# Two-layer token mixer: RWKV recurrence, softmax attention, output projection, normalisation

A Trainium2 kernel in Tile, and a series of changes to it. Each change is traced through the code, then its result is given.

Each layer projects its input, runs an RWKV recurrence in both directions over ten waves of 128 tokens, runs two kinds of softmax attention, and multiplies the gated result by `wout` before a normalisation. In `rwkv`, `wave_pre` to `wave_merge` prepare later waves while `wave_chain` steps the state through the three `X` tiles, and `out_load` and `out_block` finish blocks of tokens. TensorE does the matmuls and transposes into PSUM, two slots of tag "pp" serving most of them in `rwkv`; VectorE, ScalarE and GpSimd do the elementwise work, and DMAs pass data through DRAM tiles. Tile derives waits from the recorded accesses and grants the slots of one tag in the order of the code's first writes. `follow` and `behind` only add NoSync edges that steer the order of scheduling.

## The inputs

The reference program's inputs, by name, type and shape:

~~~text
x: float32 [1, 1024, 1024]
c: float32 [1, 1024]
ctx: float32 [1, 256, 1024]
c_ctx: float32 [1024]
w_mod: float32 [2, 1024, 3072]
b_mod: float32 [2, 3072]
w_in: float32 [2, 1024, 3712]
w_out: float32 [2, 1024, 1024]
rwkv_conv: float32 [2, 3, 1280]
decay_w0: float32 [2, 2, 384]
decay_w2: float32 [2, 2, 32, 384]
iclr_a0: float32 [2, 2, 384]
iclr_a2: float32 [2, 2, 32, 384]
rwkv_k_k: float32 [2, 384]
rwkv_k_a: float32 [2, 384]
rwkv_r_k: float32 [2, 6, 64]
rwkv_gn_g: float32 [2, 384]
rwkv_gn_b: float32 [2, 384]
gqa_q_norm: float32 [2, 64]
gqa_k_norm: float32 [2, 64]
na_rpb: float32 [2, 4, 15, 31]
ln_g: float32 [2, 1024]
ln_b: float32 [2, 1024]
~~~

## The kernel

This version passes the check below. Parts that the changes do not touch are left out, as marked.

~~~python
from contextlib import ExitStack
import numpy as np
import concourse.bass as bass
import concourse.tile as tile
from concourse import mybir
F32 = mybir.dt.float32
F32R = mybir.dt.float32r
AF = mybir.ActivationFunctionType
ALU = mybir.AluOpType
AX = mybir.AxisListType
PSUM = bass.MemoryType.PSUM
DRAM = bass.MemoryType.DRAM
D = 1024
T = 1280
TC = 256
TL = 1024
DEPTH = 2
NM = 29
KT = 8
BLK = ((0, 256), (256, 512), (768, 512))
GAP = ((0, 256), (257, 512), (769, 512))
LN_EPS = 1e-5
RMS_EPS = 1e-6
GN_EPS = 64e-5
ALPHA = float((2 * DEPTH) ** 0.25)
EM05 = float(np.exp(-0.5))
CH = 32
M_R, M_K, M_V, M_DA, M_RG = (0, 1, 2), (3, 4, 5), (6, 7, 8), 9, (10, 11, 12)
M_AQ, M_AK, M_AV, M_AG = (13, 14, 15), 16, 17, (18, 19, 20)
M_NQ, M_NK, M_NV, M_NG = (21, 22), (23, 24), (25, 26), (27, 28)
PC_W, PC_KK, PC_KA, PC_RK, PC_GG, PC_GB, PC_A0, PC_QN, PC_KN, PC_LG, PC_LB, NPC = (
    0, 30, 33, 36, 39, 42, 45, 51, 52, 53, 61, 69)
def grouped(t, out=False):
    return t.rearrange("p (g r c) -> p r g c" if out else "p (r g c) -> p r g c", g=8, c=8)
def body(tc, a):
    nc = tc.nc
    st = ExitStack()
    const = st.enter_context(tc.tile_pool(name="const", bufs=1))
    dram = st.enter_context(tc.tile_pool(name="dram", bufs=1, space=DRAM))
    def cload(name, shape, eng):
        t = const.tile(shape, F32, tag="c_" + name, name="c_" + name)
# ... lines 42 to 46 left out
    pp = const.tile([128, DEPTH, NPC], F32, tag="pp", name="pp")
    nc.gpsimd.dma_start(out=pp, in_=a["pp"].rearrange("l p n -> p l n"))
    bmod = const.tile([128, DEPTH, 24], F32, tag="bmod", name="bmod")
    nc.gpsimd.dma_start(out=bmod, in_=a["bmod"].rearrange("l p n -> p l n"))
    nhalf = const.tile([128, 1], F32, tag="nhalf", name="nhalf")
    nc.vector.memset(nhalf, -0.5)
    eps = const.tile([128, 4], F32, tag="eps", name="eps")
    for i, e in enumerate((64 * RMS_EPS, RMS_EPS, GN_EPS, LN_EPS / ALPHA ** 2)):
        nc.vector.memset(eps[:, i:i + 1], e)
    dp = const.tile([128, DEPTH, 16], F32, tag="dp", name="dp")
# ... lines 57 to 61 left out
    sg = const.tile([128, KT, 2], F32, tag="sg", name="sg")
# ... lines 63 to 65 left out
    mods = [const.tile([128, 24, 2], F32, tag=f"mod{l}", name=f"mod{l}") for l in range(DEPTH)]
    def mod_load(pool, l, g, k):
        wt = pool.tile([128, 1024], F32, tag="wm", name="wm")
# ... lines 69 to 75 left out
    def mod_spread(groups, pool, psum):
        todo = [(l, g, k) for l, g in groups for k in range(KT)]
        acc = pool.tile([128, 256], F32, tag="am", name="am")
        silu32 = pool.tile([128, KT, 32], F32, tag="silu32", name="silu32")
# ... lines 80 to 83 left out
        for i, (l, g, k) in enumerate(todo):
            pm = psum.tile([128, 512], F32, tag="st", name="pmod")
# ... lines 86 to 95 left out
            if k == KT - 1:
                pt = psum.tile([128, 512], F32, tag="st", name="pt")[:, 0:16].rearrange("p (m j) -> p m j", j=2)
# ... lines 98 to 102 left out
    def dt_(name, shape, dt=F32):
        return dram.tile(shape, dt, tag=name, name=name)
# ... lines 105 to 118 left out
    def open_h(l):
        s1 = ExitStack()
        hp = s1.enter_context(tc.tile_pool(name=f"h{l}", bufs=1, side="right", reuse_waits="tile"))
        hhi = hp.tile([128, KT, T], F32R, tag="hhi", name="hhi")
        hlo = hp.tile([128, KT, T], F32R, tag="hlo", name="hlo")
# ... lines 124 to 133 left out
    def load_weights(l, wp, m, bufs):
# ... lines 135 to 137 left out
        for i in range(2):
            wf = wp.tile([128, nk, 128], F32, tag="wf", name="wf", bufs=2 if bufs > 3 else 1)
            nc.sync.dma_start(out=wf, in_=src[:, nk * i:nk * (i + 1)])
            wh = wp.tile([128, nk, 128], F32R, tag="wh", name="wh", bufs=bufs)
            wl = wp.tile([128, nk, 128], F32R, tag="wl", name="wl", bufs=bufs)
# ... lines 143 to 146 left out
    def first_weights(l, later=False):
        sw = ExitStack()
        wp = sw.enter_context(tc.tile_pool(name=f"w{l}", bufs=2, reuse_waits="tile"))
# ... lines 150 to 154 left out
    def layer_proj(l, hd, fw, lay, mid):
# ... lines 156 to 160 left out
        sp = s2.enter_context(tc.tile_pool(name=f"s{l}", bufs=2, reuse_waits="tile"))
        lay.update(lowrank(l, const, s2.enter_context(tc.tile_pool(name=f"aw{l}", bufs=1, reuse_waits="tile"))))
        aw = lay["aw"]
        op_ = s1.enter_context(tc.tile_pool(name=f"o{l}", bufs=2, side="right", reuse_waits="tile"))
        pj = s1.enter_context(tc.tile_pool(name=f"pj{l}", bufs=3, space=PSUM, side="right"))
        sq_ = ExitStack()
        pq = sq_.enter_context(tc.tile_pool(name=f"pq{l}", bufs=4, space=PSUM))
        def load_w(m):
            return load_weights(l, wps[-1], m, 5 if len(wps) == 1 else 3)
        def block(w, b, evac, pool=None):
            t0, n = BLK[b]
            ps = pj.tile([128, 512], F32, tag="pj", name="pj") if pool is None else pool.tile([128, 512], F32, tag="pq", name="pf")
# ... lines 173 to 181 left out
        def conv_raw():
            raw = sp.tile([128, 1283], F32, tag="raw", name="raw")
# ... lines 184 to 189 left out
        def conv(m, raw, tag, blocks=(0, 1, 2)):
            o = sp.tile([128, 1281], F32, tag=tag, name=tag)
# ... lines 192 to 215 left out
        for i in range(4):
            stg = sp.tile([128, T], F32, tag=("kkh", "rv")[i % 2], name="stg", bufs=1)
            for j in range(3):
                nc.sync.dma_start(out=stg[32 * j:32 * j + 32, :], in_=dd_d[32 * i:32 * i + 32, :])
            if i < 2:
                d = sp.tile([98, T], F32R, tag="v", name="zstk")
                nc.vector.memset(stg[96:98, :], 1.0)
                nc.scalar.copy(d, stg[0:98, :])
            else:
                d = sp.tile([96, T], F32R, tag=f"astk{i}", name="astk", bufs=1)
# ... lines 226 to 230 left out
        for c in range(3):
            k = conv_proj(M_K[c], "k") if c else conv(M_K[0], first[1][2][0], "k")
            kkh = sp.tile([128, 1281], F32, tag="kkh", name="kkh", bufs=1)
# ... lines 234 to 236 left out
            rv = sp.tile([128, 1281], F32, tag="rv", name="rv", bufs=1)
            nc.gpsimd.memset(rv[:, 256:257], 1.0)
            for b in allb:
                t0, n = GAP[b]
                ps = pq.tile([128, 512], F32, tag="pq", name="ps")
# ... lines 242 to 249 left out
            for b in allb:
                t0, n = GAP[b]
                u0 = BLK[b][0]
                p1 = sp.tile([128, 512], F32, tag="p1", name="p1", bufs=3)
                p2 = sp.tile([128, 512], F32, tag="p2", name="p2")
# ... lines 255 to 257 left out
                for d in range(2):
                    ps = pq.tile([128, 512], F32, tag="pq", name="psa")
                    nc.tensor.matmul(out=ps[:, :n], lhsT=aw[d][0:96, 128 * c:128 * c + 128], rhs=astk[d][:, u0:u0 + n], start=True, stop=True)
                    th = sp.tile([128, 512], F32, tag=f"th{d}", name="th")
                    nc.scalar.activation(out=th[:, :n], in_=ps[:, :n], func=AF.Tanh, scale=0.5, bias=dp[:, l, 6 + 3 * d + c:7 + 3 * d + c])
                    kd = sp.tile([128, 512], F32, tag=f"kd{d}", name="kd")
# ... lines 264 to 274 left out
            for g in range(3):
                tts = range(4 * g, min(4 * g + 4, 10))
                pt = pq.tile([128, 4, 128], F32, tag="pq", name="pt")
# ... lines 278 to 280 left out
                vt = sp.tile([128, 4, 128], F32, tag="vt", name="vt")
# ... lines 282 to 285 left out
            for b, p1 in bonus:
                t0, n = GAP[b]
                u0 = BLK[b][0]
                p2 = sp.tile([128, 512], F32, tag="p2", name="p2")
                ps = pq.tile([128, 512], F32, tag="pq", name="psb")
# ... lines 291 to 295 left out
        sp = s3.enter_context(tc.tile_pool(name=f"t{l}", bufs=2, reuse_waits="tile"))
        rope = []
        def qk_proj(m, gcol, e, sc, dst, blocks):
            raw = sp.tile([128, T], F32, tag="qr", name="qr")
            sq = sp.tile([128, T], F32, tag="sq", name="sq")
# ... lines 301 to 306 left out
            for b in blocks:
                t0, n = BLK[b]
                ps = pq.tile([128, 512], F32, tag="pq", name="psn")
# ... lines 310 to 313 left out
            if not rope:
                for nm in ("cos", "sin"):
                    rope.append(sp.tile([128, TL], F32, tag=nm, name=nm, bufs=1))
                    nc.sync.dma_start(out=rope[-1], in_=a[nm])
            cos, sin = rope
            rot = sp.tile([128, TL], F32, tag="rot", name="rot")
# ... lines 320 to 331 left out
        def n_proj(m, scale, dst, blocks):
            def ev(b, ps):
                t0, n = BLK[b]
                o = op_.tile([128, 512], F32, tag="o", name="o")
# ... lines 336 to 338 left out
        def g_proj(m, dst, blocks):
            def ev(b, ps):
                t0, n = BLK[b]
                o = op_.tile([128, 512], F32, tag="o", name="o")
# ... lines 343 to 346 left out
        def pair(dst, i):
            return dst[2 * i:2 * i + 2].rearrange("h d t -> (h d) t")
# ... lines 349 to 352 left out
        wvh = sp.tile([128, KT, 384], F32R, tag="wvh", name="wvh", bufs=1)
        wvl = sp.tile([128, KT, 384], F32R, tag="wvl", name="wvl", bufs=1)
        for g in range(KT):
            wf = wps[-1].tile([128, 384], F32, tag="wf", name="wf", bufs=2)
# ... lines 357 to 361 left out
        for tt in range(10):
            tsl = slice(128 * tt, 128 * tt + 128)
            ps = pj.tile([128, 384], F32, tag="pj", name="pv")
# ... lines 365 to 368 left out
            o = op_.tile([128, 384], F32, tag="o", name="ov")
# ... lines 370 to 382 left out
        wps.append(s1.enter_context(tc.tile_pool(name=f"v{l}", bufs=2, side="right", reuse_waits="tile")))
# ... lines 384 to 390 left out
    def h_first(hd):
        sw, wp, load = first_weights(0, later=True)
        with ExitStack() as es:
            wq = es.enter_context(tc.tile_pool(name="wm", bufs=3, reuse_waits="tile"))
            xp = es.enter_context(tc.tile_pool(name="xs", bufs=3, reuse_waits="tile"))
            es.enter_context(tc.tile_pool(name="pn", bufs=4, space=PSUM))
            pm = es.enter_context(tc.tile_pool(name="pm", bufs=1, space=PSUM))
            silu32 = xp.tile([128, KT, 32], F32, tag="silu32", name="silu32", bufs=1)
            nc.gpsimd.memset(silu32, 0.0)
            nc.vector.tensor_copy(silu32[:, :, 0:2], silu)
            sel = xp.tile([128, 2], F32, tag="sel", name="sel", bufs=1)
# ... lines 402 to 404 left out
            for m in range(KT):
                wt = wq.tile([128, KT, 256], F32, tag="wt", name="wt")
                nc.sync.dma_start(out=wt, in_=a["wm0"][m])
                x = xp.tile([128, T], F32, tag="x", name="x")
# ... lines 409 to 411 left out
                ps = pm.tile([128, 512], F32, tag="pm", name="pm")
# ... lines 413 to 415 left out
                rows = xp.tile([128, 256], F32, tag="rows", name="rows", bufs=2)
# ... lines 417 to 422 left out
                tmp = xp.tile([128, T], F32, tag="xm", name="xm", bufs=2)
# ... lines 424 to 430 left out
    def lowrank(l, pool, apool):
        zw = [pool.tile([98, 384], F32R, tag=f"zw{d}", name=f"zw{d}") for d in range(2)]
        aw = [apool.tile([96, 384], F32R, tag=f"aw{d}", name=f"aw{d}") for d in range(2)]
        with tc.tile_pool(name=f"lr{l}", bufs=2) as lp:
            for dst, src, w0 in ((zw, "w2", 1), (aw, "a2", 0)):
                for d in range(2):
                    s = lp.tile([98, 384], F32, tag="s", name="s")
# ... lines 438 to 448 left out
    def follow(ins, prev):
        tc.add_manual_dep(ins.ins, prev.ins.name, mybir.DependencyInfo(mybir.DependencyClass.NoSync, mybir.DependencyReason.DATA), reason="order")
    QSA = ((32 * 3, 32 * 1), (32 * 2, 32 * 0))
    QV = ((32 * 2, 32 * 0), (32 * 3, 32 * 1))
    NW = T // 128
# ... lines 454 to 457 left out
    def rwkv(l, lay):
        last = l == DEPTH - 1
        es = ExitStack()
        rp = es.enter_context(tc.tile_pool(name=f"rw{l}", bufs=1, reuse_waits="tile"))
        r2 = es.enter_context(tc.tile_pool(name=f"rx{l}", bufs=1, reuse_waits="tile"))
        r3 = es.enter_context(tc.tile_pool(name=f"ry{l}", bufs=1, reuse_waits="tile"))
        pb = es.enter_context(tc.tile_pool(name=f"pb{l}", bufs=1, space=PSUM))
        pa = es.enter_context(tc.tile_pool(name=f"pa{l}", bufs=2, space=PSUM))
        bank = pb.tile([128, 512], F32, tag="ch", name="ch")
# ... lines 467 to 469 left out
        tri = rp.tile([128, 2, 128], F32, tag="tri", name="tri")
        nc.sync.dma_start(out=tri, in_=a["tri"])
        msk = rp.tile([128, 2, 64], F32, tag="msk", name="msk")
        nc.sync.dma_start(out=msk, in_=a["msk"])
        omk = rp.tile([128, 32], F32, tag="omk", name="omk")
        nc.sync.dma_start(out=omk, in_=a["omk"])
        G = [rp.tile([128, 4, 3, 2, 64], F32, tag=f"G{i}", name=f"G{i}") for i in range(6)]
        S = [rp.tile([128, 4, 3, 2, 64], F32, tag=f"S{i}", name=f"S{i}") for i in range(4)]
# ... lines 478 to 481 left out
        NX = 3
        X = [rp.tile([128, 2, 3, 2, 64], F32, tag=f"X{i}", name=f"X{i}") for i in range(NX)]
        nc.gpsimd.memset(X[0], 0.0)
        lin = rp.tile([128, 16, 16], F32, tag="lin", name="lin")
# ... lines 486 to 488 left out
        mark = {}
        def behind(ins, eng):
            if eng in mark:
                follow(ins, mark[eng])
        def wave_pre(w):
            dc = r2.tile([128, 2, 4, 3], F32, tag="dc", name="dc", bufs=4)
            prep[w] = dict(dc=dc, d=[], g=[])
            for d in range(2):
                t0 = 128 * wave_block(w, d)
                need_r = not (last and t0 < TC)
                ld = {}
                for nm, ix in (("r", 0), ("kk", 1), ("kd", 2 + d), ("bd", 4 + d)):
                    if nm == "r" and not need_r:
                        continue
                    t = r3.tile([128, 3, 128], F32, tag="ld" + nm, name="ld" + nm, bufs=2 if nm == "r" else 1)
                    nc.sync.dma_start(out=t, in_=rw_d[ix, :, :, t0:t0 + 128].rearrange("c p t -> p c t"))
                    ld[nm] = t
                ps = pa.tile([128, 384], F32, tag="pp", name="psz")
                zs = r2.tile([98, 128], F32R, tag="zs", name="zs")
                nc.gpsimd.dma_start(out=zs, in_=zs_d[d, :, t0:t0 + 128])
                nc.tensor.matmul(out=ps, lhsT=zs, rhs=zw[d], start=True, stop=True)
                th = r3.tile([128, 384], F32, tag="th", name="th")
                nc.scalar.activation(out=th, in_=ps, func=AF.Tanh, scale=0.5)
                nc.vector.tensor_scalar(out=th, in0=th, scalar1=1.0, scalar2=None, op0=ALU.add)
                cu = pa.tile([128, 3, 4, 32], F32, tag="pp", name="pcu")
                for c in range(3):
                    nc.tensor.matmul(out=cu[:, c], lhsT=th[:, 128 * c:128 * c + 128], rhs=tri[:, d], start=True, stop=True)
                lp = r3.tile([128, 3, 4, 33], F32, tag="lp", name="lp")
                iv = r3.tile([128, 3, 4, 32], F32, tag="iv", name="iv")
                o = 1 - d
                nc.gpsimd.memset(lp[:, :, :, 32 * d:32 * d + 1], 1.0)
                nc.scalar.activation(out=lp[:, :, :, o:o + 32], in_=cu, func=AF.Exp, scale=-0.5 * EM05)
                nc.scalar.activation(out=iv, in_=cu, func=AF.Exp, scale=0.5 * EM05)
                nc.scalar.copy(dc[:, d], lp[:, :, :, 32 * o:32 * o + 1].rearrange("p c j o -> p (j o) c"))
                kb = r2.tile([128, 3, 4, 64], F32, tag="kb", name="kb", bufs=2)
                v4 = lambda t: t.rearrange("p c (j t) -> p c j t", t=32)
                nc.vector.tensor_tensor(out=kb[:, :, :, 32 * d:32 * d + 32], in0=v4(ld["kd"]), in1=iv, op=ALU.mult)
                nc.gpsimd.tensor_tensor(out=kb[:, :, :, 32 - 32 * d:64 - 32 * d], in0=v4(ld["bd"]), in1=iv, op=ALU.mult)
                g = G[(2 * w + d) % 6]
                for p in range(2):
                    rs_ = slice(64 * p, 64 * p + 64)
                    gv = g[rs_, :, :, p, :].rearrange("q j c f -> q c j f")
                    nc.gpsimd.memset(g[64 - 64 * p:128 - 64 * p, :, :, p, 0:64 if need_r else 32], 0.0)
                    nc.gpsimd.tensor_tensor(out=gv[:, :, :, 0:32], in0=v4(ld["kk"])[rs_], in1=lp[rs_, :, :, d:d + 32], op=ALU.mult)
                    if need_r:
                        nc.gpsimd.tensor_tensor(out=gv[:, :, :, 32:64], in0=v4(ld["r"])[rs_], in1=lp[rs_, :, :, o:o + 32], op=ALU.mult)
                prep[w]["g"].append(g)
                prep[w]["d"].append((kb, 64 if need_r else 32))
        def wave_low(w):
            for d in range(2):
                for p in range(2):
                    q = QSA[d][p]
                    nc.sync.dma_start(out=ls_d[w % 2, q:q + 32], in_=prep[w]["g"][d][q:q + 32, :, :, p, 0:32])
            for d in range(2):
                for p in range(2):
                    q = QSA[d][p]
                    for b in range(2):
                        ln = 64 * d + 24 * (1 - p) + 12 * b
                        nc.sync.dma_start(out=lin[ln:ln + 12], in_=ls_d[w % 2, q + 16 * b:q + 16 * b + 16, :, :, 16 * b:16 * b + 16].rearrange("i j c t -> (j c) i t"))
        def wave_gram(w):
            for d in range(2):
                g, kb = prep[w]["g"][d], prep[w]["d"][d][0]
                nr = prep[w]["d"][d][1]
                for h in range(2):
                    gt = pa.tile([128, 3, 2, 64], F32, tag="pp", name="gt")
                    for c in range(3):
                        for i in range(2):
                            nc.tensor.matmul(out=gt[64 * i:64 * i + 64, c, :, :nr], lhsT=kb[:, c, 2 * h + i, :], rhs=g[:, 2 * h + i, c, :, :nr],
                                             start=True, stop=True, tile_position=(0, 64 * i))
                    for i in range(2):
                        rs_ = slice(64 * i, 64 * i + 64)
                        for p in range(2):
                            nc.vector.tensor_tensor(out=g[64 - 64 * p:128 - 64 * p, 2 * h + i, :, p, :nr], in0=gt[rs_, :, p, :nr],
                                                    in1=msk[rs_, d, :nr].unsqueeze(1).to_broadcast([64, 3, nr]), op=ALU.mult)
        def wave_kt(w):
            prep[w]["s"] = S[2 * w % 4:2 * w % 4 + 2]
            for d in range(2):
                g, kb = prep[w]["s"][d], prep[w]["d"][d][0]
                for h in range(2):
                    kt = pa.tile([128, 3, 128], F32, tag="pp", name="kt")
                    for c in range(3):
                        nc.tensor.transpose(kt[:, c, :], kb[:, c, 2 * h:2 * h + 2, :].rearrange("q j f -> q (j f)"), ident)
                    for p in range(2):
                        os_ = slice(64 - 64 * p, 128 - 64 * p)
                        for j in range(2):
                            nc.scalar.copy(g[os_, 2 * h + j, :, p, :], kt[64 * j:64 * j + 64, :, 64 * p:64 * p + 64])
        def wave_inv(w):
            nn = r2.tile([128, 16, 16], F32, tag="nn", name="nn")
            behind(nc.vector.tensor_copy(nn[0:64], lin[0:64].rearrange("p i t -> p t i")), "v")
            behind(nc.vector.tensor_copy(nn[64:128], lin[64:128]), "v")
            e = r2.tile([128, 16, 16], F32, tag="e", name="e")
            nc.gpsimd.memset(e, 0.0)
            nc.gpsimd.memset(e.rearrange("p i t -> p (i t)")[:, 0:256:17], 1.0)
            tmp_ = r2.tile([128, 64], F32, tag="tmp", name="tmp")
            for j in range(15):
                n = 15 - j
                tmp = tmp_[:, 0:n * (j + 1)].rearrange("p (n k) -> p n k", k=j + 1)
                nc.vector.tensor_tensor(out=tmp, in0=nn[:, j + 1:, j:j + 1].to_broadcast([128, n, j + 1]),
                                        in1=e[:, j:j + 1, :j + 1].to_broadcast([128, n, j + 1]), op=ALU.mult)
                nc.vector.tensor_tensor(out=e[:, j + 1:, :j + 1], in0=e[:, j + 1:, :j + 1], in1=tmp, op=ALU.subtract)
            ee = r2.tile([128, 16, 2, 16], F32, tag="nn", name="ee")
            for d in range(2):
                ls_ = slice(64 * d, 64 * d + 64)
                nc.vector.tensor_copy(ee[ls_, :, 1 - d, :], e[ls_].rearrange("p i t -> p t i"))
                nc.scalar.copy(ee[ls_, :, d, :], e[ls_])
            for d in range(2):
                for p in range(2):
                    q = QSA[d][p]
                    for b in range(2):
                        ln = 64 * d + 24 * (1 - p) + 12 * b
                        nc.sync.dma_start(
                            out=inv_d[w % 2, q + 16 * b:q + 16 * b + 16, :, :, 16 * b:16 * b + 16].rearrange("i x c t -> c (i x) t"),
                            in_=ee[ln:ln + 12].rearrange("p i x t -> p (i x) t"))
            di = r2.tile([128, 2, 4, 3, 32], F32, tag="di", name="di")
            nc.sync.dma_start(out=di.rearrange("p x j c t -> p x (j c) t"), in_=inv_d[w % 2])
            prep[w]["di"] = di
        def wave_merge(w):
            gs, di = prep[w]["g"], prep[w]["di"]
            po = di[:, 0]
            tt = r2.tile([128, 4, 3, 32], F32, tag="tt", name="tt", bufs=2)
            for x_, lhs in enumerate((None, po)):
                mg = pa.tile([128, 4, 3, 32], F32, tag="pp", name="mg")
                for j in range(4):
                    for c in range(3):
                        for d in range(2):
                            for p in range(2):
                                q = QSA[d][p]
                                nc.tensor.matmul(out=mg[q:q + 32, j, c, :], lhsT=(gs[d][q:q + 32, j, c, p, 0:32] if lhs is None else lhs[q:q + 32, j, c, :]),
                                                 rhs=di[q:q + 32, x_, j, c, :], start=True, stop=True, tile_position=(q, q))
                if lhs is None:
                    nc.vector.tensor_tensor(out=po, in0=mg, in1=omk.unsqueeze(1).unsqueeze(1).to_broadcast([128, 4, 3, 32]), op=ALU.mult)
                else:
                    nc.vector.tensor_tensor(out=tt, in0=mg, in1=di[:, 1], op=ALU.subtract)
            prep[w]["tt"] = tt
        def wave_chain(w):
            pr = prep.pop(w)
            gs, ss, dc, tt = pr["g"], pr["s"], pr["dc"], pr["tt"]
            yst = None
            if not (last and w < 2):
                yst = r2.tile([128, 4, 3, 64], F32, tag="yst", name="yst")
            for j in range(4):
                s = 4 * w + j
                x, xn = X[s % NX], X[(s + 1) % NX]
                jc = (j, 3 - j)
                for d in range(2):
                    t0 = 128 * wave_block(w, d) + 32 * jc[d]
                    for p in range(2):
                        q, qs = QV[d][p], QSA[d][p]
                        nc.sync.dma_start(out=x[q:q + 32, d, :, p, :],
                                          in_=vt_d[t0:t0 + 32, :].rearrange("t (c e v) -> t c e v", c=3, e=2)[:, :, p, :])
                        ms = nc.gpsimd.memset(x[qs:qs + 32, d, :, p, :], 0.0)
                for c in range(3):
                    for d in range(2):
                        for p in range(2):
                            q = QSA[d][p]
                            nc.tensor.matmul(out=rs[q:q + 32, c, :], lhsT=gs[d][:, jc[d], c, p, 0:32], rhs=x[:, d, c, p, :],
                                             start=True, stop=True, tile_position=(0, q))
                rsb = r2.tile([128, 3, 64], F32, tag="rsb", name="rsb")
                nc.scalar.copy(rsb, rs)
                for f in pend:
                    f()
                pend.clear()
                for c in range(3):
                    for d in range(2):
                        for p in range(2):
                            q = QSA[d][p]
                            nc.tensor.matmul(out=sa[q:q + 32, c, :], lhsT=tt[q:q + 32, jc[d], c, :], rhs=rsb[q:q + 32, c, :],
                                             start=True, stop=True, tile_position=(q, q))
                for d in range(2):
                    for p in range(2):
                        q = QSA[d][p]
                        eng = nc.scalar.copy if (d, p) != (1, 1) else nc.vector.tensor_copy
                        eng(x[q:q + 32, d, :, p, :], sa[q:q + 32])
                for d in range(2):
                    for c in range(3):
                        for p in range(2):
                            nc.tensor.matmul(out=z[64 * p:64 * p + 64, d, c, :], lhsT=ss[d][:, jc[d], c, p, :], rhs=x[:, d, c, p, :],
                                             start=True, stop=True, tile_position=(0, 64 * p))
                if s < 4 * NW - 1:
                    for p in range(2):
                        o = slice(64 * p, 64 * p + 64)
                        up = nc.vector.tensor_tensor(out=xn[o, :, :, p, :], in0=z[o], in1=dcj(dc[o, 0, j], j), op=ALU.mult)
                    if j == 1:
                        mark.update(v=up, g=ms)
                if yst is not None:
                    pend.append(lambda j=j, x=x, jc=jc: out_step(w, j, x, jc, gs, yst))
            for f in pend:
                f()
            pend.clear()
        def out_step(w, j, x, jc, gs, yst):
            y = pa.tile([128, 3, 64], F32, tag="pp", name="py")
            for c in range(3):
                for d in range(2):
                    for p in range(2):
                        q = QSA[d][p]
                        nc.tensor.matmul(out=y[q:q + 32, c, :], lhsT=gs[d][:, jc[d], c, p, 32:64], rhs=x[:, d, c, p, :],
                                         start=True, stop=True, tile_position=(0, q))
            nc.scalar.copy(yst[:, j], y)
            if j == 3:
                for d in range(2):
                    for p in range(2):
                        q = QSA[d][p]
                        nc.sync.dma_start(out=y_d[d, 128 * w:128 * w + 128, :][:, 192 * p:192 * p + 192].rearrange("(j t) f -> t j f", t=32),
                                          in_=yst[q:q + 32].rearrange("t j c v -> t j (c v)"))
        def dcj(v, j):
            return bass.AP(tensor=v.tensor, offset=v.offset, ap=[v.ap[0], [21 - 6 * j, 2], [1, 3], [0, 64]])
        hv = lambda t: t.rearrange("p h v -> p (h v)")
        def out_load(b, odd):
            t4 = ("th", "iv") if odd else ("ldkd", "ldbd")
            if odd:
                y, yb = r3.tile([128, 6, 64], F32, tag="ldkk", name="yo", bufs=1), r3.tile([128, 6, 64], F32, tag="lp", name="yo")
            else:
                y, yb = (r3.tile([128, 6, 64], F32, tag="ldr", name="yo", bufs=2) for _ in range(2))
            bv, gt = (r3.tile([128, 3, 128], F32, tag=t, name="go", bufs=1) for t in t4)
            ts_ = slice(128 * b, 128 * b + 128)
            nc.sync.dma_start(out=hv(y), in_=y_d[0, ts_, :])
            for j in range(4):
                st_ = (7 if b < 2 else 47) - 4 * b - j
                nc.sync.dma_start(out=hv(yb)[32 * j:32 * j + 32], in_=y_d[1, 32 * st_:32 * st_ + 32, :])
            nc.sync.dma_start(out=bv, in_=rw_d[6, :, :, ts_].rearrange("c p t -> p c t"))
            nc.sync.dma_start(out=gt, in_=gate_d[0:3, :, ts_].rearrange("c p t -> p c t"))
            return ts_, y, yb, bv, gt
        def out_block(ts_, y, yb, bv, gt):
            behind(nc.gpsimd.tensor_tensor(out=y, in0=y, in1=yb, op=ALU.add), "g")
            sm = r3.tile([128, 2, 6], F32, tag="sm", name="sm")
            behind(nc.vector.tensor_reduce(out=sm[:, 0], in_=y, op=ALU.add, axis=AX.X), "v")
            nc.vector.tensor_scalar(out=sm[:, 0], in0=sm[:, 0], scalar1=-1.0 / 64, scalar2=None, op0=ALU.mult)
            nc.vector.tensor_tensor(out=y, in0=y, in1=sm[:, 0].unsqueeze(2).to_broadcast([128, 6, 64]), op=ALU.add)
            nc.scalar.activation(out=yb, in_=y, func=AF.Square)
            nc.vector.tensor_reduce(out=sm[:, 1], in_=yb, op=ALU.add, axis=AX.X)
            nc.vector.tensor_scalar(out=sm[:, 1], in0=sm[:, 1], scalar1=1.0 / 64, scalar2=GN_EPS, op0=ALU.mult, op1=ALU.add)
            nc.gpsimd.tensor_tensor(out=sm[:, 1], in0=sm[:, 1], in1=nhalf[:, 0:1].to_broadcast([128, 6]), op=ALU.pow)
            nc.vector.tensor_tensor(out=yb.rearrange("p (c e) v -> p e c v", e=2), in0=y.rearrange("p (e c) v -> p e c v", e=2),
                                    in1=sm[:, 1].rearrange("p (e c) -> p e c", e=2).unsqueeze(3).to_broadcast([128, 2, 3, 64]), op=ALU.mult)
            ps = pa.tile([128, 3, 128], F32, tag="pp", name="pso")
            for c in range(3):
                nc.tensor.transpose(ps[:, c], hv(yb)[:, 128 * c:128 * c + 128], ident)
            for c in range(3):
                nc.scalar.activation(out=y.rearrange("p (c e) v -> p c (e v)", e=2)[:, c], in_=ps[:, c], func=AF.Identity,
                                     scale=pp[:, l, PC_GG + c:PC_GG + c + 1], bias=pp[:, l, PC_GB + c:PC_GB + c + 1])
            ybc = y.rearrange("p (c e) v -> p c (e v)", e=2)
            nc.gpsimd.tensor_tensor(out=ybc, in0=ybc, in1=bv, op=ALU.add)
            nc.vector.tensor_tensor(out=ybc, in0=ybc, in1=gt, op=ALU.mult)
            nc.sync.dma_start(out=yg_d[0:3, :, ts_].rearrange("c p t -> p c t"), in_=ybc)
        stages = dict(p=wave_pre, g=wave_gram, l=wave_low, i=wave_inv, k=wave_kt, m=wave_merge)
        waiting, loaded = [], []
        for w in range(-3, NW):
            if w >= 0:
                wave_chain(w)
            for f in loaded:
                out_block(*f)
            loaded = []
            for c in "ikpglm":
                v = w + (2 if c in "ikm" else 3)
                if 0 <= v < NW:
                    stages[c](v)
            waiting += (11 - w, w) if w > 5 else (0, 1) if w == 1 and not last else ()
            for i in range(2 if w > 5 else 1):
                if waiting:
                    loaded.append(out_load(waiting.pop(0), i))
        for f in pend:
            f()
        for f in loaded:
            out_block(*f)
        es.close()
    def attention(l):
        last = l == DEPTH - 1
        lo = TC if last else 0
        es = ExitStack()
        kw = dict(side="right", reuse_waits="tile")
        ap1 = es.enter_context(tc.tile_pool(name=f"at{l}", bufs=1, **kw))
        ap2 = es.enter_context(tc.tile_pool(name=f"au{l}", bufs=2, **kw))
        pst = es.enter_context(tc.tile_pool(name=f"pst{l}", bufs=2, space=PSUM, side="right"))
        py = es.enter_context(tc.tile_pool(name=f"py{l}", bufs=1, space=PSUM, side="right"))
        wn = es.enter_context(tc.tile_pool(name=f"wn{l}", bufs=1, **kw))
        ms = mod_spread(((1, 2),) if last else ((0, 2), (1, 1), (1, 0)), wn, pst)
        onec = ap1.tile([128, 32], F32, tag="onec", name="onec")
        nc.vector.memset(onec, 1.0)
        nl = [0]
        k2s = [ap1.tile([65, T], F32R, tag=f"k2{i}", name=f"k2{i}") for i in range(2)]
        for z in k2s:
            nc.vector.tensor_scalar(out=z[64:65, :], in0=ident[64:65, 0:64].unsqueeze(2).to_broadcast([1, 64, 20]), scalar1=0.0, scalar2=1.0, op0=ALU.mult, op1=ALU.add)
        nk = [0]
        def dup(src, c0=0):
            nl[0] += 1
            sg_ = ap2.tile([128, T], F32, tag="k1", name="stg") if nl[0] == 2 else ap2.tile([128, T], F32, tag="stg", name="stg", bufs=1)
            eng = nc.scalar if nl[0] <= 2 else nc.sync
            for i in range(2):
                eng.dma_start(out=sg_[64 * i:64 * i + 64, c0:], in_=src[:, c0:])
            return sg_
        def load_k(h):
            sg_ = dup(k_d[h])
            k1 = ap2.tile([128, T], F32R, tag="k1", name="k1")
            k2 = k2s[nk[0] % 2]
            nk[0] += 1
            nc.scalar.copy(k1, sg_)
            nc.gpsimd.tensor_tensor(out=k2[0:64, :], in0=sg_[0:64, :], in1=k1[0:64, :], op=ALU.subtract)
            return k1, k2
        def load_q(h):
            sg_ = dup(q_d[h], lo)
            q1 = ap2.tile([128, T], F32R, tag="q1", name="q1")
            q2 = ap2.tile([65, T], F32R, tag="q2", name="q2")
            nc.scalar.copy(q1[:, lo:], sg_[:, lo:])
            nc.scalar.copy(q2[0:64, lo:], q1[0:64, lo:])
            nc.gpsimd.tensor_tensor(out=q1[64:128, lo:], in0=sg_[64:128, lo:], in1=q1[64:128, lo:], op=ALU.subtract)
            return q1, q2
        def load_v(src, col):
            v = ap2.tile([128, 10, 64], F32, tag="v", name="v")
            nc.sync.dma_start(out=v, in_=src[:, :, col:col + 64].rearrange("j p c -> p j c"))
            return v
        def pair_max(q, k, jobs, nq, bias):
            nm = ap2.tile([128, 8], F32, tag="nm", name="nm")
            for i, job in enumerate(jobs):
                q0 = job["q0"]
                for qt in range(nq // 128):
                    qc = q0 + 128 * qt
                    pcs = job["parts"](qt)
                    mx = ap2.tile([128, 4], F32, tag="mx", name="mx", bufs=4)
                    for n_, (c0, o, bcol) in enumerate(pcs):
                        sp_ = pst.tile([128, 512], F32, tag="sm", name="sm", bufs=2)
# ... lines 809 to 817 left out
            for i, job in enumerate(jobs):
                q0 = job["q0"]
                mt = pst.tile([128, 512], F32, tag="sm", name="mt", bufs=2)
# ... lines 821 to 824 left out
        def pair_main(q, k, v, jobs, nq, och, bias, end):
            gt = ap2.tile([128, 512], F32, tag="gt", name="gtl")
# ... lines 827 to 833 left out
            y = py.tile([128, 512], F32, tag="y", name="y")
            acc = [ap2.tile([128, 512], F32, tag=f"acc{i}", name=f"acc{i}", bufs=1) for i in range(2)]
# ... lines 836 to 862 left out
            for g in range(len(jobs[0]["steps"])):
                new = []
                for i, job in enumerate(jobs):
                    tiles = job["steps"][g]
                    sp_ = pst.tile([128, 512], F32, tag="st", name="st")
# ... lines 868 to 874 left out
                    pt = ap2.tile([128, 512], F32, tag=f"pt{i}", name=f"pt{i}", bufs=3)
# ... lines 876 to 898 left out
            ls = pst.tile([128, 512], F32, tag="st", name="ls")
# ... lines 900 to 906 left out
            ys = ap2.tile([128, 512], F32, tag="ys", name="ys")
            nc.scalar.copy(ys[:, :nq], y[:, :nq])
            rl = ap2.tile([128, 256], F32, tag="rl", name="rl")
# ... lines 910 to 913 left out
            def inv():
                tp = pst.tile([128, 4, 128], F32, tag="st", name="tp")
                for x_ in range(nx):
                    nc.tensor.transpose(tp[0:pc, x_, :], rl[:, pc * x_:pc * x_ + pc], ident)
                rc = ap2.tile([128, 2, 4], F32, tag="rc", name="rc")
                nc.vector.reciprocal(rc[0:pc, :nx], tp[0:pc, :nx, 0:128:32])
                rb = ap2.tile([128, 4, 2, 64], F32, tag="rb", name="rb", bufs=1)
# ... lines 921 to 924 left out
            def spread():
                rb = rt.pop()
                tb = pst.tile([128, 4, 128], F32, tag="st", name="tb")
# ... lines 928 to 977 left out
        def na_head(h):
            k, q, v = load_k(2 + h), load_q(6 + h), load_v(vn_d, 64 * h)
            bs = ap2.tile([128, 896], F32, tag="bs", name="bs", bufs=1)
            nc.sync.dma_start(out=bs, in_=a["bs"][l, h])
            bt = ap2.tile([128, 1152], F32, tag="bt", name="bt")
# ... lines 983 to 991 left out
        while True:
# ... lines 993 to 1017 left out
            cur = nxt
            if cur is None:
                break
        for f in tail:
            f()
        for _ in ms:
            pass
        es.close()
    def out_weights(l, es, est):
        w1 = es.enter_context(tc.tile_pool(name=f"ow{l}", bufs=1, reuse_waits="tile"))
        last = l == DEPTH - 1
        w3 = es.enter_context(tc.tile_pool(name=f"oy{l}", bufs=2, reuse_waits="tile")) if last else None
        w0 = est.enter_context(tc.tile_pool(name=f"of{l}", bufs=2 if last else 4, reuse_waits="tile"))
        wh, wl = [], []
        for m in range(8):
            wf = w0.tile([128, KT, 128], F32, tag="wf", name="wf")
            nc.sync.dma_start(out=wf, in_=a["wout"][l, m].rearrange("p (k c) -> p k c", k=KT))
            wh.append(w1.tile([128, KT, 128], F32R, tag=f"wh{m}", name="wh"))
            wl.append(w1.tile([128, KT, 128], F32R, tag=f"wl{m}", name="wl"))
            nc.scalar.copy(wh[m], wf)
            (nc.vector, nc.gpsimd)[m % 2].tensor_tensor(out=wl[m], in0=wf, in1=wh[m], op=ALU.subtract)
        return w1, wh, wl, w3
    def out_proj(l, so, ow, x_src, x_dst, hd):
        es = ExitStack()
        last = l == DEPTH - 1
        w1, wh, wl, w3 = ow
        if w3 is None:
            w3 = so.enter_context(tc.tile_pool(name=f"oy{l}", bufs=2, reuse_waits="tile"))
        pj = [so.enter_context(tc.tile_pool(name=f"oj{l}", bufs=3, space=PSUM))]
        n = 256
        NY = 10
        got = {}
        def fetch(b, ys, ks):
            t0 = 256 * b
            for k in ks:
                yf = w3.tile([128, n], F32, tag="yf", name="yf", bufs=8 if last else 2)
                got[b] = nc.sync.dma_start(out=yf, in_=yg_d[k, :, t0:t0 + n])
                yh = w3.tile([128, n], F32R, tag="yh", name="yh", bufs=NY)
                yl = w3.tile([128, n], F32R, tag="yl", name="yl", bufs=NY)
                nc.scalar.copy(yh, yf)
                nc.gpsimd.tensor_tensor(out=yl, in0=yf, in1=yh, op=ALU.subtract)
                ys.append((yh, yl))
        w2 = es.enter_context(tc.tile_pool(name=f"ox{l}", bufs=2, side="right", reuse_waits="tile"))
        kord = ((6, 7, 3, 0, 1, 2, 4, 5), (6, 7, 5, 0, 1, 2, 3, 4))[l]
        order = [2, 3, 4, 1] + ([] if last else [0])
        ys = []
        fetch(order[0], ys, kord)
        pj.append(es.enter_context(tc.tile_pool(name=f"ok{l}", bufs=4, space=PSUM, side="right")))
        pl = es.enter_context(tc.tile_pool(name=f"ol{l}", bufs=1, space=PSUM, side="right"))
        nb = [0]
        def bank():
            nb[0] += 1
            return pj[0 if (nb[0] - 1) % 7 < 3 else 1].tile([128, 512], F32, tag="pj", name="pj")
        gm = w2.tile([128, KT, 2], F32, tag="gm", name="gm", bufs=1)
        nc.vector.tensor_scalar(out=gm, in0=mods[l][:, 16:24, :], scalar1=0.5 / ALPHA, scalar2=None, op0=ALU.mult)
        ones = w2.tile([128, 128], F32, tag="ones", name="ones", bufs=1)
        nc.vector.memset(ones, 1.0)
        def half(i, ys):
            ps = [bank() for m in range(4)]
            for x_, k in enumerate(kord):
                yh, yl = ys[x_]
                for m in range(4 * i, 4 * i + 4):
                    p_ = ps[m % 4][:, :n]
                    nc.tensor.matmul(out=p_, lhsT=wh[m][:, k], rhs=yh, start=(x_ == 0), stop=False)
                    nc.tensor.matmul(out=p_, lhsT=wh[m][:, k], rhs=yl, start=False, stop=False)
                    nc.tensor.matmul(out=p_, lhsT=wl[m][:, k], rhs=yh, start=False, stop=(x_ == KT - 1))
                yield ps
# ... lines 1085 to 1088 left out
        if not last:
            gb = w2.tile([128, 2, KT, 2], F32, tag="gb", name="gb", bufs=1)
# ... lines 1091 to 1095 left out
        def norm(b, s):
            t0 = 256 * b
            sq = w2.tile([128, KT, n], F32, tag="sq", name="sq", bufs=1)
            mb = w2.tile([128, n], F32, tag="mb", name="mb")
            tot = w2.tile([128, n], F32, tag="tot", name="tot", bufs=1)
# ... lines 1101 to 1104 left out
            pm = pl.tile([128, 2, n], F32, tag="pl", name="pm")
# ... lines 1106 to 1125 left out
        def norm_last(b, s):
            t0 = 256 * b
            sq = w2.tile([128, KT, n], F32, tag="sq", name="sq", bufs=1)
            pm = pl.tile([128, 2, n], F32, tag="pl", name="pm")
# ... lines 1130 to 1135 left out
            mb = w2.tile([128, n], F32, tag="mb", name="mb")
# ... lines 1137 to 1143 left out
            mb = w2.tile([128, n], F32, tag="mb", name="mb")
# ... lines 1145 to 1148 left out
            for ks in parts:
# ... lines 1150 to 1153 left out
                for m in ks:
# ... lines 1155 to 1157 left out
                    else:
                        nc.gpsimd.tensor_scalar(out=s[:, m], in0=s[:, m], scalar1=g_, scalar2=b_, op0=ALU.mult, op1=ALU.add)
                if last:
                    nc.sync.dma_start(out=x_dst[:, kr, o0:o0 + n], in_=s[:, kr])
            if not last:
                nc.gpsimd.dma_start(out=x_dst[:, :, o0:o0 + n], in_=s)
            yield
        nm = iter(())
        for x_, b in enumerate(order):
            s = w2.tile([128, KT, n], F32, tag="s", name="s", bufs=3)
            follow(nc.sync.dma_start(out=s, in_=x_src[:, :, 256 * b:256 * b + n]), got[b])
# ... lines 1169 to 1173 left out
            add(b, 0, ps, s)
            if nxt is not None:
                fetch(nxt, yn, kord[0:NY - KT])
            for k, ps in enumerate(half(1, ys)):
                if k == 4:
# ... lines 1179 to 1201 left out
    with tc.tile_pool(name="zt", bufs=1) as ztp:
        zt = ztp.tile([128, 384], F32, tag="zt", name="zt")
# ... lines 1204 to 1216 left out
def arrays(inp):
# ... lines 1218 to 1239 left out
    o["cos"] = f(np.tile(np.cos(ang), (2, 1)).astype(np.float32))
    o["sin"] = f(np.tile(np.sin(ang) * sgn, (2, 1)).astype(np.float32))
    o["win"] = f(w_in.reshape(DEPTH, KT, 128, NM, 128).transpose(0, 3, 2, 1, 4).reshape(DEPTH, NM, 128, 1024))
    o["wout"] = f(np.asarray(inp["w_out"]).reshape(DEPTH, KT, 128, 8, 128).transpose(0, 3, 2, 1, 4).reshape(DEPTH, 8, 128, 1024))
    def cols(z):
        return np.asarray(z).reshape(DEPTH, -1, 128).transpose(0, 2, 1)
# ... lines 1246 to 1259 left out
    o["msk"] = f(np.stack([np.tile(fw, (4, 1)), np.tile(bw, (4, 1))], 1).astype(np.float32))
# ... lines 1261 to 1269 left out
    rowok = (rr[None, :] >= rs[:, None]) & (rr[None, :] < rs[:, None] + 8)
    def table(q0, nq, k0, nk, q_first):
        qc, kc = (8 * np.arange(g0, g0 + n)[:, None, None] + np.arange(8)[None, None, :] + 0 * rr[None, :, None] for g0, n in ((q0, nq), (k0, nk)))
        qr, kr = (np.broadcast_to(rr[None, :, None], z.shape) for z in (qc, kc))
# ... lines 1274 to 1279 left out
_SHAPE = (128, KT, TL)
def kernel(**inputs):
# ... lines 1282 to 1285 left out
    aps = {n: nc.dram_tensor(n, v.shape, mybir.dt.from_np(v.dtype), kind="ExternalInput").ap() for n, v in arr.items()}
    aps["out"] = nc.dram_tensor("out", _SHAPE, F32, kind="ExternalOutput").ap()
# ... lines 1288 to 1293 left out
~~~

## The check

Each version is built for the chip and then run in the instruction-level simulator with its race detector on. The run must end, and the outputs must be finite and agree with the reference within bounds. A version can fail by a data race (a PSUM bank conflict among them), a semaphore race, a deadlock, NaN or inf, wrong values, a read of memory that it has not written, or a refusal by the build. The simulator fills memory that was never written with NaN and refuses most reads of bytes that still belong to an earlier tile. Tile gives a tile its slot at its first write; tiles of one tag take their slots in the order in which the code first writes them, while other ready work may be reordered; a deadlock over slots is found when the kernel is built.

## Change 1, to the kernel above

~~~diff
--- before.py
+++ after.py
@@ -513,7 +513,7 @@
                 cu = pa.tile([128, 3, 4, 32], F32, tag="pp", name="pcu")
                 for c in range(3):
                     nc.tensor.matmul(out=cu[:, c], lhsT=th[:, 128 * c:128 * c + 128], rhs=tri[:, d], start=True, stop=True)
-                lp = r3.tile([128, 3, 4, 33], F32, tag="lp", name="lp")
+                lp = r2.tile([128, 3, 4, 33], F32, tag="lp", name="lp")
                 iv = r3.tile([128, 3, 4, 32], F32, tag="iv", name="iv")
                 o = 1 - d
                 nc.gpsimd.memset(lp[:, :, :, 32 * d:32 * d + 1], 1.0)
@@ -574,8 +574,8 @@
                             nc.scalar.copy(g[os_, 2 * h + j, :, p, :], kt[64 * j:64 * j + 64, :, 64 * p:64 * p + 64])
         def wave_inv(w):
             nn = r2.tile([128, 16, 16], F32, tag="nn", name="nn")
-            behind(nc.vector.tensor_copy(nn[0:64], lin[0:64].rearrange("p i t -> p t i")), "v")
-            behind(nc.vector.tensor_copy(nn[64:128], lin[64:128]), "v")
+            nc.vector.tensor_copy(nn[0:64], lin[0:64].rearrange("p i t -> p t i"))
+            nc.vector.tensor_copy(nn[64:128], lin[64:128])
             e = r2.tile([128, 16, 16], F32, tag="e", name="e")
             nc.gpsimd.memset(e, 0.0)
             nc.gpsimd.memset(e.rearrange("p i t -> p (i t)")[:, 0:256:17], 1.0)
~~~

The change allocates `lp` in `wave_pre` from pool `r2` instead of `r3`, leaving `out_load`'s `yb` on the `r3` tag "lp", and drops `behind` from both `nn` copies in `wave_inv`. Two things are to be checked: whether `rp`, `r2` and `r3` fit in SBUF with a "lp" slot in each of the latter two, and whether tracked dependencies alone order the `nn` copies against every access to `lin`.

`lp` is [128, 3, 4, 33] F32, 1,584 bytes per partition, and `out_load`'s `yb` is [128, 6, 64], 1,536 bytes. They shared one `r3` slot; now `r2` gains a slot for the 1,584 bytes of `lp` and the `r3` slot shrinks to 1,536. The printed tiles add to 73,344 bytes in `rp`, 21,936 in `r2` and 12,336 in `r3`, about 105 KiB. The Trainium skill's SBUF page leaves roughly 208 KiB usable per partition, so with the added 1.5 KiB these three pools take about half of it; what else is open then is partly set by lines left out. With separate slots, neither tile waits for the other.

`lin` is one persistent tile. `wave_low`'s DMAs write it, and the two `nn` copies read it. The loop string "ikpglm" calls `wave_inv(w + 2)` before `wave_low(w + 3)`, and `wave_low(w + 2)` ran one iteration earlier. Both the read after the write and the next write after the read are therefore recorded accesses that Tile turns into waits. `behind` added only a NoSync edge to an `X` update, which touches neither `lin` nor `nn`.

Copies that move earlier still wait for the single "nn" slot, held by the previous wave's `ee` until its DMAs finish. Those DMAs need nothing from the new `nn`.

Verdict: it passes the check.

Result: the version passed the check.

## Change 2, to the kernel above

~~~diff
--- before.py
+++ after.py
@@ -636,7 +636,7 @@
                         q, qs = QV[d][p], QSA[d][p]
                         nc.sync.dma_start(out=x[q:q + 32, d, :, p, :],
                                           in_=vt_d[t0:t0 + 32, :].rearrange("t (c e v) -> t c e v", c=3, e=2)[:, :, p, :])
-                        ms = nc.gpsimd.memset(x[qs:qs + 32, d, :, p, :], 0.0)
+                        nc.gpsimd.memset(x[qs:qs + 32, d, :, p, :], 0.0)
                 for c in range(3):
                     for d in range(2):
                         for p in range(2):
@@ -667,9 +667,7 @@
                 if s < 4 * NW - 1:
                     for p in range(2):
                         o = slice(64 * p, 64 * p + 64)
-                        up = nc.vector.tensor_tensor(out=xn[o, :, :, p, :], in0=z[o], in1=dcj(dc[o, 0, j], j), op=ALU.mult)
-                    if j == 1:
-                        mark.update(v=up, g=ms)
+                        nc.vector.tensor_tensor(out=xn[o, :, :, p, :], in0=z[o], in1=dcj(dc[o, 0, j], j), op=ALU.mult)
                 if yst is not None:
                     pend.append(lambda j=j, x=x, jc=jc: out_step(w, j, x, jc, gs, yst))
             for f in pend:
~~~

The change stops recording `ms` and `up` and removes `mark.update`, so `mark` stays empty and `behind` adds no edge. Two things are to be checked: whether data dependencies alone order the `nn` copies in `wave_inv` and the first operations of `out_block` after what they read, and whether "nn", "sm" and the `out_load` slots are granted without a cycle when those operations are free to move earlier.

The `nn` copies read `lin`, which the DMAs of `wave_low` wrote one iteration earlier; the next `wave_low` comes after `wave_inv` in "ikpglm". In `out_block` the first add reads `y` and `yb`, written by one and four DMAs of `out_load`, and the reduce into `sm` reads the sum. Those DMAs read `y_d`, stored by `out_step` at `j == 3`, which the closing `pend` loop of `wave_chain` has already traced. Each pair is a tracked access; the edges of `mark` were NoSync and named only `X` writes.

"nn" passes from `nn` to `ee` to the next wave's `nn`, each needing only earlier work. "sm" has one slot, and a second `out_block` waits only for the first.

In layer 0, `out_load(0, 0)` at w = 1 takes both "ldr" slots, "ldkd" and "ldbd". `out_block(0)` is traced before `wave_pre(5)`, and its `pso` follows the four `py` tiles of `wave_chain(2)` in "pp", none of which reads wave 5; block 1 does the same one wave later. Odd loads start at w = 6, after the last `wave_pre`, wave 9. No slot waits on later work.

Verdict: it passes the check.

Result: the version passed the check.

## Change 3, to the kernel above

This one passes the check and is taken as given; a later change starts from it.

~~~diff
--- before.py
+++ after.py
@@ -513,7 +513,7 @@
                 cu = pa.tile([128, 3, 4, 32], F32, tag="pp", name="pcu")
                 for c in range(3):
                     nc.tensor.matmul(out=cu[:, c], lhsT=th[:, 128 * c:128 * c + 128], rhs=tri[:, d], start=True, stop=True)
-                lp = r3.tile([128, 3, 4, 33], F32, tag="lp", name="lp")
+                lp = r2.tile([128, 3, 4, 33], F32, tag="lp", name="lp")
                 iv = r3.tile([128, 3, 4, 32], F32, tag="iv", name="iv")
                 o = 1 - d
                 nc.gpsimd.memset(lp[:, :, :, 32 * d:32 * d + 1], 1.0)
@@ -696,7 +696,7 @@
         def out_load(b, odd):
             t4 = ("th", "iv") if odd else ("ldkd", "ldbd")
             if odd:
-                y, yb = r3.tile([128, 6, 64], F32, tag="ldkk", name="yo", bufs=1), r3.tile([128, 6, 64], F32, tag="lp", name="yo")
+                y, yb = r3.tile([128, 6, 64], F32, tag="ldkk", name="yo", bufs=1), r2.tile([128, 6, 64], F32, tag="lp", name="yo")
             else:
                 y, yb = (r3.tile([128, 6, 64], F32, tag="ldr", name="yo", bufs=2) for _ in range(2))
             bv, gt = (r3.tile([128, 3, 128], F32, tag=t, name="go", bufs=1) for t in t4)
@@ -1025,9 +1025,7 @@
         es.close()
     def out_weights(l, es, est):
         w1 = es.enter_context(tc.tile_pool(name=f"ow{l}", bufs=1, reuse_waits="tile"))
-        last = l == DEPTH - 1
-        w3 = es.enter_context(tc.tile_pool(name=f"oy{l}", bufs=2, reuse_waits="tile")) if last else None
-        w0 = est.enter_context(tc.tile_pool(name=f"of{l}", bufs=2 if last else 4, reuse_waits="tile"))
+        w0 = est.enter_context(tc.tile_pool(name=f"of{l}", bufs=4, reuse_waits="tile"))
         wh, wl = [], []
         for m in range(8):
             wf = w0.tile([128, KT, 128], F32, tag="wf", name="wf")
@@ -1036,29 +1034,27 @@
             wl.append(w1.tile([128, KT, 128], F32R, tag=f"wl{m}", name="wl"))
             nc.scalar.copy(wh[m], wf)
             (nc.vector, nc.gpsimd)[m % 2].tensor_tensor(out=wl[m], in0=wf, in1=wh[m], op=ALU.subtract)
-        return w1, wh, wl, w3
+        return w1, wh, wl
     def out_proj(l, so, ow, x_src, x_dst, hd):
         es = ExitStack()
         last = l == DEPTH - 1
-        w1, wh, wl, w3 = ow
-        if w3 is None:
-            w3 = so.enter_context(tc.tile_pool(name=f"oy{l}", bufs=2, reuse_waits="tile"))
+        w1, wh, wl = ow
+        w3 = so.enter_context(tc.tile_pool(name=f"oy{l}", bufs=2, reuse_waits="tile"))
         pj = [so.enter_context(tc.tile_pool(name=f"oj{l}", bufs=3, space=PSUM))]
         n = 256
         NY = 10
-        got = {}
         def fetch(b, ys, ks):
             t0 = 256 * b
             for k in ks:
-                yf = w3.tile([128, n], F32, tag="yf", name="yf", bufs=8 if last else 2)
-                got[b] = nc.sync.dma_start(out=yf, in_=yg_d[k, :, t0:t0 + n])
+                yf = w3.tile([128, n], F32, tag="yf", name="yf", bufs=2)
+                nc.sync.dma_start(out=yf, in_=yg_d[k, :, t0:t0 + n])
                 yh = w3.tile([128, n], F32R, tag="yh", name="yh", bufs=NY)
                 yl = w3.tile([128, n], F32R, tag="yl", name="yl", bufs=NY)
                 nc.scalar.copy(yh, yf)
                 nc.gpsimd.tensor_tensor(out=yl, in0=yf, in1=yh, op=ALU.subtract)
                 ys.append((yh, yl))
         w2 = es.enter_context(tc.tile_pool(name=f"ox{l}", bufs=2, side="right", reuse_waits="tile"))
-        kord = ((6, 7, 3, 0, 1, 2, 4, 5), (6, 7, 5, 0, 1, 2, 3, 4))[l]
+        kord = (6, 3, 4, 5, 0, 1, 2, 7)
         order = [2, 3, 4, 1] + ([] if last else [0])
         ys = []
         fetch(order[0], ys, kord)
@@ -1165,7 +1161,7 @@
         nm = iter(())
         for x_, b in enumerate(order):
             s = w2.tile([128, KT, n], F32, tag="s", name="s", bufs=3)
-            follow(nc.sync.dma_start(out=s, in_=x_src[:, :, 256 * b:256 * b + n]), got[b])
+            nc.sync.dma_start(out=s, in_=x_src[:, :, 256 * b:256 * b + n])
             nxt = order[x_ + 1] if x_ + 1 < len(order) else None
             yn = []
             for k, ps in enumerate(half(0, ys)):
~~~

## Change 4, on top of change 3

~~~diff
--- before.py
+++ after.py
@@ -667,9 +667,7 @@
                 if s < 4 * NW - 1:
                     for p in range(2):
                         o = slice(64 * p, 64 * p + 64)
-                        up = nc.vector.tensor_tensor(out=xn[o, :, :, p, :], in0=z[o], in1=dcj(dc[o, 0, j], j), op=ALU.mult)
-                    if j == 1:
-                        mark.update(v=up, g=ms)
+                        nc.vector.tensor_tensor(out=xn[o, :, :, p, :], in0=z[o], in1=dcj(dc[o, 0, j], j), op=ALU.mult)
                 if yst is not None:
                     pend.append(lambda j=j, x=x, jc=jc: out_step(w, j, x, jc, gs, yst))
             for f in pend:
~~~

The change removes `up` and `mark.update` from `wave_chain`, so `mark` stays empty and `behind` adds no edge anywhere. Two things are to be checked: whether the `lin` reads in `wave_inv` and the `y`, `yb` reads in `out_block` are ordered by tracked dependencies alone, and whether the "lp" slot in `r2`, shared by `wave_pre` and `out_load`, passes between its tiles without a cycle in any permitted schedule.

`lin` is written by the DMAs of `wave_low(w + 2)`, read by the two copies of `wave_inv(w + 2)` an iteration later, and rewritten by `wave_low(w + 3)` after them. In `out_block` the add reads `y` and `yb`, whose only earlier writers are `out_load`'s DMAs, and the reduce reads the add's output. All of these are tile accesses that Tile records, so the waits remain; `behind` had contributed NoSync edges to `X` instructions, which carry none of this data.

The "lp" tag has one slot in `r2`. Twenty `lp` tiles come first, two per wave; `wave_pre(9)` is called at w = 6, and the first odd `out_load` follows it in that iteration. Each `lp` is freed by the `dc` copy and the `gv` products, which read `kk` and `r`. In layer 0 the "ldr" slots for `r` are lent to `out_load` at w = 1 and w = 2, and `out_block(0)` and `out_block(1)` precede `wave_pre(5)` and `wave_pre(6)`; between each load and its `pso`, only `py` tiles of the wave just chained are first written in "pp".

Later, four odd `yb` tiles use the slot, each read by its `out_block` before the next odd load. Every holder is freed by earlier code.

Verdict: it passes the check.

Result: the version passed the check.

## Change 5, to the kernel above

~~~diff
--- before.py
+++ after.py
@@ -765,10 +765,6 @@
         onec = ap1.tile([128, 32], F32, tag="onec", name="onec")
         nc.vector.memset(onec, 1.0)
         nl = [0]
-        k2s = [ap1.tile([65, T], F32R, tag=f"k2{i}", name=f"k2{i}") for i in range(2)]
-        for z in k2s:
-            nc.vector.tensor_scalar(out=z[64:65, :], in0=ident[64:65, 0:64].unsqueeze(2).to_broadcast([1, 64, 20]), scalar1=0.0, scalar2=1.0, op0=ALU.mult, op1=ALU.add)
-        nk = [0]
         def dup(src, c0=0):
             nl[0] += 1
             sg_ = ap2.tile([128, T], F32, tag="k1", name="stg") if nl[0] == 2 else ap2.tile([128, T], F32, tag="stg", name="stg", bufs=1)
@@ -779,10 +775,10 @@
         def load_k(h):
             sg_ = dup(k_d[h])
             k1 = ap2.tile([128, T], F32R, tag="k1", name="k1")
-            k2 = k2s[nk[0] % 2]
-            nk[0] += 1
+            k2 = ap2.tile([65, T], F32R, tag="k2", name="k2")
             nc.scalar.copy(k1, sg_)
             nc.gpsimd.tensor_tensor(out=k2[0:64, :], in0=sg_[0:64, :], in1=k1[0:64, :], op=ALU.subtract)
+            nc.vector.tensor_scalar(out=k2[64:65, :], in0=sg_[64:65, :], scalar1=0.0, scalar2=1.0, op0=ALU.mult, op1=ALU.add)
             return k1, k2
         def load_q(h):
             sg_ = dup(q_d[h], lo)
~~~

The change replaces the two persistent `k2s` tiles by a rotating `k2` from `ap2`, whose row 64 each `load_k` fills from `sg_[64:65, :]` times zero plus one. Two things are to be checked: whether row 64 of `sg_` is fully written and finite when read, so that the row is exactly one, and whether "k2" and "stg" slots are released in time with `k2` rotating and `sg_` having another reader.

`load_k` calls `dup(k_d[h])` with `c0=0`, so the second DMA fills `sg_[64:128, :]` over all 1,280 columns. Row 64 is a second copy of row 0 of the head. `nc.scalar.copy(k1, sg_)` already reads all 128 rows, so the values are written and as finite as those the passing kernel multiplies. The VectorE op gives x * 0.0 + 1.0, exactly one, in `k2[64:65, :]`, and the subtract fills rows 0 to 63, so all 65 rows are written before use.

Each `k2` takes 5,120 bytes. Two leave `ap1` and two arrive in `ap2`, whose default is `bufs=2`, so the total is equal.

In the kernel `k2s[nk[0] % 2]` is overwritten at every second following `load_k`. Correct values there require every reader of the older head's `k2` to stand earlier in the code. The rotating slot is thus freed by work traced before the new tile. The subtract already had to wait for those same readers, with `sg_` held meanwhile; the new reader of `sg_` waits for nothing else, so the one "stg" slot is held on no new condition.

Verdict: it passes the check.

Result: the version passed the check.

## Change 6, on top of change 4

~~~diff
--- before.py
+++ after.py
@@ -733,9 +733,6 @@
         for w in range(-3, NW):
             if w >= 0:
                 wave_chain(w)
-            for f in loaded:
-                out_block(*f)
-            loaded = []
             for c in "ikpglm":
                 v = w + (2 if c in "ikm" else 3)
                 if 0 <= v < NW:
@@ -763,10 +760,6 @@
         onec = ap1.tile([128, 32], F32, tag="onec", name="onec")
         nc.vector.memset(onec, 1.0)
         nl = [0]
-        k2s = [ap1.tile([65, T], F32R, tag=f"k2{i}", name=f"k2{i}") for i in range(2)]
-        for z in k2s:
-            nc.vector.tensor_scalar(out=z[64:65, :], in0=ident[64:65, 0:64].unsqueeze(2).to_broadcast([1, 64, 20]), scalar1=0.0, scalar2=1.0, op0=ALU.mult, op1=ALU.add)
-        nk = [0]
         def dup(src, c0=0):
             nl[0] += 1
             sg_ = ap2.tile([128, T], F32, tag="k1", name="stg") if nl[0] == 2 else ap2.tile([128, T], F32, tag="stg", name="stg", bufs=1)
@@ -777,10 +770,10 @@
         def load_k(h):
             sg_ = dup(k_d[h])
             k1 = ap2.tile([128, T], F32R, tag="k1", name="k1")
-            k2 = k2s[nk[0] % 2]
-            nk[0] += 1
+            k2 = ap2.tile([65, T], F32R, tag="k2", name="k2")
             nc.scalar.copy(k1, sg_)
             nc.gpsimd.tensor_tensor(out=k2[0:64, :], in0=sg_[0:64, :], in1=k1[0:64, :], op=ALU.subtract)
+            nc.vector.tensor_scalar(out=k2[64:65, :], in0=sg_[64:65, :], scalar1=0.0, scalar2=1.0, op0=ALU.mult, op1=ALU.add)
             return k1, k2
         def load_q(h):
             sg_ = dup(q_d[h], lo)
~~~

The change removes the per-wave `out_block` calls and the reset of `loaded`, leaving all of them after the loop, and gives `load_k` a rotating `k2` with its ones row computed from `sg_`. Two things are to be checked: whether `out_load` tiles free their `r3` slots before later `wave_pre` and `out_load` calls need them, given the "pp" order, and whether `sg_[64:65, :]` is written and finite.

At w = 1 in layer 0, `out_load(0, 0)` takes both "ldr" slots for `y` and `yb`, the one "ldkd" slot for `bv` and the one "ldbd" slot for the gate. Their last readers are in `out_block`, now traced only after the loop. At w = 2 `wave_pre(5)` asks for the same tags.

To free `bv`, `out_block(0)` must add it to values that the Identity activations read from `pso`. `pso` is a "pp" tile, and first writes of "pp" go in code order, so it comes after the `gt` tiles of `wave_gram(5)`. Those need `kb`, the product of `ld["kd"]` and `iv`, and `ld["kd"]` waits for the "ldkd" slot held by `bv`. The circle is closed. Beside it, `ld["r"]` waits for "ldr", so the first direction's `lp` keeps its only `r2` slot and the second direction's `lp` waits too.

`sg_[64:65, :]` is sound: `dup` writes rows 64 to 127 over all columns with the head's data, and zero times it plus one is one. The circle in `rwkv` stops the build whatever attention does.

Verdict: it deadlocks.

Result: the version deadlocked.

~~~text
DeadlockException: Deadlock detected!
Tile ldkd_5244 (needed by I-5245, InstDMACopy from kernel.py::504) is waiting for a slot of tag 'ldkd' (without tag= or offset=, a tile's tag is its name) of pool 'ry0' (bufs=1); all of that tag's slots are held by go_4877.
Tile ldbd_5246 (needed by I-5247, InstDMACopy from kernel.py::504) is waiting for a slot of tag 'ldbd' (without tag= or offset=, a tile's tag is its name) of pool 'ry0' (bufs=1); all of that tag's slots are held by go_4878.
Tile lp_5293 (needed by I-5295, InstMemset from kernel.py::519) is waiting for a slot of tag 'lp' (without tag= or offset=, a tile's tag is its name) of pool 'rx0' (bufs=1); all of that tag's slots are held by lp_5259.
[cut]
~~~
